# A change to a kernel

A Trainium2 kernel in raw Bass. Each change is traced through the code before it is run; then its result is given, and at the end why.

## The inputs

From the reference program:

~~~python
D_MODEL = 1024
BATCH = 1
SEQ = 256
DEPTH = 1
DEC_BATCH = 1
DEC_SEQ = 64
PAST_LEN = 128
CHUNK = 64
QBLOCK = 128
GLA_HEADS = 4
GLA_DK = D_MODEL // 8
GLA_DV = D_MODEL // 4
GLA_LOW_RANK = 16
GLA_TAU = 16.0
SB_HEADS = 16
SB_DH = D_MODEL // SB_HEADS
N_GROUPS = 4
EXPERTS_PER_GROUP = 8
N_EXPERTS = N_GROUPS * EXPERTS_PER_GROUP
TOP_K_IN_GROUP = 2
EXPERT_FF = D_MODEL // 2
DEEPNORM_ALPHA = (2.0 * DEPTH) ** 0.25
DEEPNORM_BETA = (8.0 * DEPTH) ** -0.25
LN_EPS = 1e-5
GLA_QK = GLA_HEADS * GLA_DK
GLA_V = GLA_HEADS * GLA_DV
SB_W = SB_HEADS * SB_DH
IN_SPLITS = (GLA_QK, GLA_QK, GLA_V, GLA_V, GLA_LOW_RANK, SB_W, SB_W, SB_W, D_MODEL, D_MODEL)
IN_WIDTH = sum(IN_SPLITS)
IN_OFFSETS = tuple(int(o) for o in np.cumsum(IN_SPLITS)[:-1])
kernel_name = "streaming_gla_stickbreak_hmoe"
~~~

The reference program's inputs, by name, type and shape:

~~~text
x_prompt: float32 [1, 256, 1024]
x_sample: float32 [1, 64, 1024]
cache_sb_k: float32 [1, 1, 128, 16, 64]
cache_sb_v: float32 [1, 1, 128, 16, 64]
state_gla: float32 [1, 1, 4, 128, 256]
c_prompt: float32 [1, 1024]
c_sample: float32 [1, 1024]
w_cond: float32 [1, 1024, 6144]
b_cond: float32 [1, 6144]
w_in: float32 [1, 1024, 8208]
w_gla_a2: float32 [1, 16, 512]
b_gla_a: float32 [1, 512]
gla_norm_g: float32 [1, 4, 256]
w_branch_a: float32 [1, 1024, 1024]
w_branch_b: float32 [1, 1024, 1024]
w_out: float32 [1, 1024, 1024]
ln1_g: float32 [1, 1024]
ln1_b: float32 [1, 1024]
w_group: float32 [1, 1024, 4]
b_group: float32 [1, 4]
w_router: float32 [1, 1024, 32]
b_router: float32 [1, 32]
w_exp_gate: float32 [1, 32, 1024, 512]
w_exp_up: float32 [1, 32, 1024, 512]
w_exp_down: float32 [1, 32, 512, 1024]
ln2_g: float32 [1, 1024]
ln2_b: float32 [1, 1024]
~~~

## The kernel

This version passes the check below. Parts that the changes do not touch are left out, as marked.

~~~python
from contextlib import ExitStack
import concourse.bass as bass
from concourse import mybir
F32 = mybir.dt.float32
F32R = mybir.dt.float32r
BF16 = mybir.dt.bfloat16
I32 = mybir.dt.int32
ALU = mybir.AluOpType
ACT = mybir.ActivationFunctionType
AXX = mybir.AxisListType.X
P = 128
D = 1024
KT = D // P
SEQ, DSEQ, PAST = 256, 64, 128
T = SEQ + DSEQ
TR = (128, 128, 64)
TC = (slice(0, 128), slice(128, 256), slice(256, 320))
GH, DK, DV = 4, 128, 256
SH, SD = 16, 64
RANK = 16
# ... lines 21 to 23 left out
FT = FF // P
# ... lines 25 to 30 left out
SLOTS = 64
OVER = (2 * T) // SLOTS
ROUNDS = -(-T // SLOTS) - 1
CB = 512
CW = KT * CB
DENSE_RING = 2
HI_SLOT, COND_SLOT = 2, 3
RING = 9
LAST_ORDER = (0, 2, 1)
LEVELS = 8
# ... lines 41 to 46 stand in the diff
    def chunk(matrix, col, slot=None):
        if slot is None:
            slot = sum(c[2] < DENSE_RING for c in chunks) % DENSE_RING
        chunks.append((matrix, col, slot))
    def cond(c, slot=None):
        chunk("cond", c * CB, slot)
        groups.append(("cr", c, "act", len(chunks) - 1))
        turns.append(("ct", c, "act", None))
    def turned():
        groups.extend(turns)
# ... lines 57 to 79 left out
    for name, first in (("ga", 2048), ("gta", 6160), ("gtb", 7184)):
        for i in range(KT):
            project(name, i, "in", first)
            if n % 3 == 1:
                cond(4 + n // 3, COND_SLOT)
# ... lines 85 to 90 left out
GROUPS, DENSE = projection_groups()
ND = len(DENSE)
PROJ_BANKS = 3
PROJECTIONS = [n for n, g in enumerate(GROUPS) if g[0] not in EXTRA + ("lra",)]
def group_index(name, i):
    return [g[:2] for g in GROUPS].index((name, i))
def taken_count(upto, engine):
    return sum(g[2] == engine for g in GROUPS[:upto + 1])
def build(nc, a, out):
    ctx = ExitStack()
    with ctx:
        def sb(name, shape, dt=F32, stack=ctx):
            return stack.enter_context(nc.sbuf_tensor(name, shape, dt))
        def sem(name):
            return ctx.enter_context(nc.semaphore(name))
        ident = sb("ident", [P, P])
# ... lines 107 to 122 left out
        cols = sb("cols", [P, 72])
# ... lines 124 to 128 left out
        mv = sb("mv", [P, 12, 2])
        rstd = sb("rstd", [P, 12])
# ... lines 131 to 134 left out
        w_lo = [sb(f"w_lo{i}", [P, KT, CB], F32R, s0_) for i in range(DENSE_RING)]
        w_hi = sb("w_hi", [P, KT, CB], F32R, s0_)
        s0_.close()
        ring = [sb(f"ring{i}", [P, CW]) for i in range(DENSE_RING + 1)]
# ... lines 139 to 151 left out
        s1_.close()
        mtmp = sb("mtmp", [P, 2, 512], F32, s1)
        mtmp_s = sb("mtmp_s", [DSEQ, GH, DSEQ], F32, s1)
# ... lines 155 to 158 left out
        s1_.close()
# ... lines 160 to 165 left out
        ab = [sb(f"ab{i}", [P, 512], F32, s1) for i in range(2)]
        s1_ = ExitStack()
        sp_lo = [sb(f"sp_lo{i}", [P, 512], F32R, s1_) for i in range(2)]
        s1_.close()
        sp_ = [sb(f"sp{i}", [P, 512], F32, s1) for i in range(2)]
        wgt = [sb(f"wgt{i}", [P, 512], F32, s1) for i in range(2)]
        s1_ = ExitStack()
        w_lra_lo = sb("w_lra_lo", [P, KT, RANK], F32R, s1_)
        s1_.close()
        w_lra = sb("w_lra", [P, KT, RANK], F32, s1)
        crow = sb("crow", [P, P], F32, s1)
        lraT = ab[1][0:32, 0:T]
        wa2 = sp_[1][0:32, :]
        rows = ab[0][:, 0:P]
        xt = vb
        xn = on
        ck = wgt
        ke = pd[0]
        htmp = [pd[k % 2][:, k // 2, :] for k in range(KT)]
        vtmp = [sp_[0][:, 0:T], ab[0][:, 0:T]]
        ob_hi, ob_lo = h_hi, h_lo1
        ket = la
        s1.close()
        s2 = ExitStack()
        s2_ = ExitStack()
        m_hi = sb("m_hi", [P, KT, T], F32R, s2_)
        m_lo = sb("m_lo", [P, KT, T], F32R, s2_)
        s2_.close()
# ... lines 194 to 199 left out
        cond_slot = sb("cond_slot", [P, CW], F32, s2_)
# ... lines 201 to 203 left out
        s2_.close()
        oa_lo = sb("oa_lo", [P, KT, T], F32R, s2)
        kbtok = sb("kbtok", [P, 3, D], F32, s2)
        s2.close()
# ... lines 208 to 211 left out
        s3.close()
        ring += [sb(f"ring{i}", [P, CW]) for i in range(DENSE_RING + 1, RING)]
# ... lines 214 to 241 left out
        s4.close()
        xrow = [sb(f"xrow{i}", [P, CB]) for i in range(3)]
        xg = hf[:, 1, 0:CB].rearrange("p (q c s) -> p q c s", q=4, c=2)
        gs = hf[:, 0, 0:FF]
        ystage = [sb(f"ystage{i}", [P, CB]) for i in range(3)]
        he = sb("he", [P, FT, SLOTS])
        diag = ystage[1]
        lgT = ystage[0][0:NG + E, 0:T]
        comb = [ring[3 + t // 2][:, (t % 2) * 2 * D:(t % 2 + 1) * 2 * D] for t in range(3)]
        ln2 = ring[5][:, 0:2 * D].rearrange("p (a d) -> p a d", a=2)
        ybuf = nc.dram_tensor("expert_rows", [4 * T, CB], F32, kind="Internal").ap()
        hbuf = nc.dram_tensor("expert_inputs", [2 * T, CB], F32, kind="Internal").ap()
        bank = [ctx.enter_context(nc.psum_tensor(f"bank{i}", [P, 512], F32)) for i in range(8)]
        names = """const_ready rows_in x_in lra_in misc_in vecs_in x1_in cols_t silu_ready mod_ready xn_ready xn_t xt_ready
            h_dve h_act h_pool hi_ready lo_ready lra_hi lra_lo h_moved ob_hi_ready ob_lo_ready cond_in
            proj_ready taken_act taken_dve xla_ps la_ready b_ps b_ready dec_ready exp_ready pd_ready lev_ps
            lev_taken lev_added kd_ready ke_ready ke_t ket_ready st_ps st_ready qe_ready go_ps go_ready ck_t
            ck_ready z_ready l_ready sp_ready rest_ready w_ready o_ready o_taken kb_t kb_tok on_ready on_t
            oa_ready oa_hi_ready oa_lo_ready sig_ready m_ready m_hi_ready m_lo_ready gm_t gm_added norm_ready
            norm_t hf_out gathered0 gathered1 gathered2 sidx_ready h2_dve h2_act lgt_ps lgt_ready lg_ps lg_ready ex_in ex_out rank_in rank_ps hb_t hb_ready
            flag_ready xr_ps pick_ready plan_ps plan_ready gfr_in gfr_ps gf_ready onehot_ready
            xg_t xg_ready gu_ps gs_ready hrow_ready he_t he_ready down_ps ys_ready scattered0
            scattered1 scattered2 index_ps weighted summed_pool gated_pool comb_in0 comb_in1 comb_in2 vcol_ready
            pcol_ready fin_ready stored act_chain dve_chain pool_chain gla_stored rstd_ready nrm_sum pe_passed
            pool_passed""".split()
        S = {n: sem(n) for n in names}
        chunk_in = [sem(f"chunk_in{i}") for i in range(RING)]
        class Chain:
            def __init__(self, eng, s):
                self.eng, self.s, self.n = eng, s, 0
            def add(self, ins):
                self.n += 1
                return ins.then_inc(self.s, 1)
            def done(self):
                self.eng.wait_ge(self.s, self.n)
# ... lines 277 to 289 stand in the diff
               "out": a["w_out"][0]}
        block = ctx.enter_context(nc.Block())
        @block.sync
        def _(sp):
            def expert_chunk(e, q, slot):
                s = chunk_in[slot]
                dst = ring[slot]
                if q < 2:
                    w = (a["w_exp_gate"], a["w_exp_up"])[q][0]
                    src = w[bass.ds(e, 1)].rearrange("e (p k) n -> p (e k n)", k=KT)
                    sp.dma_start(dst[:, :], src).then_inc(s, 16)
                else:
                    src = a["w_exp_down"][0][bass.ds(e, 1)].rearrange("e (p f) n -> p (e f n)", f=FT)
                    sp.dma_start(dst[:, :], src).then_inc(s, 16)
            sp.dma_start(rows[0:8, :], a["c_prompt"].rearrange("a (k p) -> (a k) p", p=P)).then_inc(S["rows_in"], 16)
# ... lines 305 to 310 stand in the diff
                    return group_index("ga", 0)
# ... lines 312 to 317 stand in the diff
                if slot == COND_SLOT and len(before) == 1:
# ... lines 319 to 326 stand in the diff
            expert_chunk(1, 2, 8)
            for q in range(3):
                sp.wait_ge(*consumed(max(n for n in range(ND) if DENSE[n][2] == q) if q < DENSE_RING else ND - 1))
                expert_chunk(0, q, q)
            sp.wait_ge(S["stored"], 32)
            sp.wait_ge(*consumed(ND - 1))
            expert_chunk(1, 0, 6)
            sp.wait_ge(S["gm_t"], 6)
            expert_chunk(2, 1, 4)
            expert_chunk(2, 2, 5)
            sp.wait_ge(S["hb_t"], 6)
            expert_chunk(2, 0, 3)
            with sp.Fori(0, E // 3 - 1) as it:
                for r in range(3):
                    for q in range(3):
                        sp.wait_ge(S[USED[q]], it * 3 + (r + 1))
                        expert_chunk(it * 3 + (3 + r), q, base(r) + q)
            for e in (30, 31):
                for q in range(3):
                    sp.wait_ge(S[USED[q]], e - 2)
                    expert_chunk(e, q, base(e) + q)
            sp.wait_ge(S["plan_ready"], 1)
            n_over = sp.value_load(plan_i[0:1, 2 * OVER:2 * OVER + 1], min_val=0, max_val=OVER)
            with sp.If(n_over > 0):
                with sp.Fori(0, n_over) as i:
                    e = sp.value_load(plan_i[0:1, bass.ds(i, 1)], min_val=0, max_val=E - 1)
                    for q in range(3):
                        sp.wait_ge(S[USED[q]], i + E)
                        expert_chunk(e, q, q)
                sp.nop()
            with sp.Else():
                sp.nop()
        @block.gpsimd
        def _(pool):
# ... lines 361 to 365 left out
            ch.add(pool.memset(ident[:, :], 0.0))
            ch.add(pool.memset(eps_col[:, :], EPS))
            ch.add(pool.memset(lraT, 1.0))
            ch.add(pool.memset(mv[:, :, :], 1.0))
            ch.add(pool.memset(silu_c[:, :, :], 0.0))
            select(ident[:, :], [[-1, P]], 0, 1, 1.0, ALU.not_equal)
            ch.done()
            pool.nop().then_inc(S["const_ready"], 1)
# ... lines 374 to 395 left out
            def iota(dst, width, pattern, base, cm):
# ... lines 397 to 399 left out
                ch.add(pool.tensor_copy(dst, iota_i[:, 0:width]))
# ... lines 401 to 407 left out
            ch.add(pool.memset(vb[DSEQ:P, 2, :], 0.0))
# ... lines 409 to 422 left out
            pool.nop().then_inc(S["const_ready"], 1)
            def rest(upto):
                while rests[0] < min(upto, len(PROJECTIONS)):
                    n = rests[0]
                    slot, c = DENSE[GROUPS[PROJECTIONS[n]][3]][2], slice((n % 4) * P, (n % 4 + 1) * P)
                    raw = ring[slot][:, :].rearrange("p (k n) -> p k n", k=KT)
                    pool.wait_ge(S["hi_ready"], n + 1)
                    pool.tensor_tensor(w_lo[slot][:, :, c], raw[:, :, c], w_hi[:, :, c].bitcast(F32), ALU.subtract)\
# ... lines 431 to 434 left out
            pool.tensor_tensor(w_lra_lo[:, :, :], w_lra[:, :, :], w_lra_hi[:, :, :].bitcast(F32), ALU.subtract)\
                .then_inc(S["lra_lo"], 1)
            for k in range(1, KT, 2):
                pool.wait_ge(S["h_act"], k // 2 + 1)
                pool.tensor_tensor(h_lo1[:, k, :], htmp[k], h_hi[:, k, :].bitcast(F32), ALU.subtract)\
# ... lines 440 to 455 left out
            pool.dma_start(x1[:, 0:2, :], a["x_prompt"][0].rearrange("(t p) d -> p t d", p=P)).then_inc(S["x1_in"], 16)
            pool.dma_start(x1[0:64, 2, :], a["x_sample"][0]).then_inc(S["x1_in"], 16)
            rest(PROJECTIONS.index(group_index("ba", 0)) + 3)
            pool.dma_start(w_route[:, :, 0:NG], a["w_group"][0].rearrange("(k p) n -> p k n", p=P)).then_inc(S["x1_in"], 16)
            pool.dma_start(w_route[:, :, NG:NG + E], a["w_router"][0].rearrange("(k p) n -> p k n", p=P)).then_inc(S["x1_in"], 16)
            rest(PROJECTIONS.index(group_index("ba", 0)) + 4)
            pool.dma_start(b_route[0:NG, :], a["b_group"].rearrange("a n -> n a")).then_inc(S["x1_in"], 16)
            pool.dma_start(b_route[NG:NG + E, :], a["b_router"].rearrange("a n -> n a")).then_inc(S["x1_in"], 16)
            rest(PROJECTIONS.index(group_index("out", 0)))
            pool.dma_start(ln1[:, 0, :], a["ln1_g"][0].partition_broadcast(P)).then_inc(S["vecs_in"], 16)
            pool.dma_start(ln1[:, 1, :], a["ln1_b"][0].partition_broadcast(P)).then_inc(S["vecs_in"], 16)
            rest(len(PROJECTIONS))
            def gather(n, r, b, before):
                pool.wait_ge(S["sidx_ready"], n + 1)
                if before:
# ... lines 471 to 501 left out
            pool.dma_start(ln2[:, 0, :], a["ln2_g"][0].partition_broadcast(P)).then_inc(S["vecs_in"], 16)
            pool.dma_start(ln2[:, 1, :], a["ln2_b"][0].partition_broadcast(P)).then_inc(S["vecs_in"], 16)
# ... lines 504 to 521 left out
                    .then_inc(S[f"comb_in{t}"], 16)
            pool.wait_ge(S["weighted"], 3)
            y1 = comb[1][:, 0:D]
            pool.tensor_tensor(y1, y1, comb[1][:, D:2 * D], ALU.add).then_inc(S["summed_pool"], 1)
            pool.wait_ge(S["summed_pool"], 1)
            pool.tensor_tensor(y1, y1, gf_rows[:, 0, :], ALU.mult).then_inc(S["gated_pool"], 1)
        @block.scalar
        def _(act):
            ch = Chain(act, S["act_chain"])
            X = nc.scalar
# ... lines 532 to 538 stand in the diff
            X.activation(silu_c[:, :, 0:2], bank[7][:, 0:16].rearrange("p (g k) -> p k g", g=2), ACT.Silu).then_inc(S["silu_ready"], 1)
            g = [0]
            def take(name, i):
                n = g[0]
                assert GROUPS[n][:2] == (name, i)
                src = bank[n % PROJ_BANKS]
                act.wait_ge(S["proj_ready"], n + 1)
                if name == "cr":
                    ins = X.activation(crow[:, :], src[:, 0:P], ACT.Copy)
                elif name == "ct":
                    ins = X.activation(mod[:, 4 * i:4 * i + 4, :], src[:, 0:P].rearrange("p (m c) -> p m c", c=32)[:, :, 0:2],
                                       ACT.Copy)
                elif name == "lra":
                    ins = X.activation(lraT[0:RANK, :], src[0:RANK, 0:T], ACT.Copy)
                elif name == "qa":
                    ins = X.activation(qa[:, i, :], src[:, 0:T], ACT.Copy, scale=DK ** -0.5)
                elif name == "qb":
                    ins = X.activation(qb[:, i, :], src[:, 0:T], ACT.Copy, scale=SD ** -0.5)
                elif name == "ka":
                    ins = X.activation(ka[:, i, :], src[:, 0:T], ACT.Copy)
                elif name == "kb":
                    ins = X.activation(kb[:, i, 0:T], src[:, 0:T], ACT.Copy)
                elif name in ("va", "vb"):
                    ins = X.activation(vtmp[i % 2], src[:, 0:T], ACT.Copy)
                elif name in ("vat", "vbt"):
                    dst = va if name == "vat" else vb
                    X.activation(dst[:, 0:2, i * P:i * P + P], src[:, 0:2 * P].rearrange("p (t d) -> p t d", t=2), ACT.Copy)
                    ins = X.activation(dst[0:64, 2, i * P:i * P + P], src[0:64, 2 * P:3 * P], ACT.Copy)
                else:
                    dst = {"ga": ga, "gta": gta, "gtb": gtb}[name]
                    ins = X.activation(dst[:, i, :], src[:, 0:T], ACT.Copy)
                ins.then_inc(S["taken_act"], 1)
# ... lines 571 to 573 left out
            def extras():
                while GROUPS[g[0]][0] in EXTRA:
                    take(*GROUPS[g[0]][:2])
            def deviation(i0, n):
                X.activation(rstd[:, i0:i0 + n], mv[:, i0:i0 + n, 1], ACT.Sqrt, bias=eps_col[:, 0:1])\
                    .then_inc(S["rstd_ready"], 1)
            act.wait_ge(S["nrm_sum"], 1)
            deviation(0, 3)
            def take_cond(order):
                for c in order:
# ... lines 584 to 590 stand in the diff
                    ch.add(X.activation(htmp[k][:, c], htmp[k][:, c], ACT.Identity, bias=mod[:, k, g_:g_ + 1],
                                        scale=mod[:, KT + k, g_:g_ + 1]))
                ch.done()
                X.activation(h_hi[:, k, :], htmp[k], ACT.Copy).then_inc(S["h_act"], 1)
            act.wait_ge(S["xt_ready"], 10)
            act.wait_ge(S["mod_ready"], 1)
            modulate(1)
            modulate(3)
            take_cond(COND_ORDER[2:4])
            act.wait_ge(S["mod_ready"], 2)
            modulate(5)
            modulate(7)
            act.dma_start(s0[:, :, :], a["state_gla"][0, 0].rearrange("h k v -> k h v")).then_inc(S["misc_in"], 16)
            def high(n):
                if n >= len(PROJECTIONS):
                    return
                i = GROUPS[PROJECTIONS[n]][3]
                c = slice((n % 4) * P, (n % 4 + 1) * P)
                act.wait_ge(*arrived(i))
                if n >= 4:
                    act.wait_ge(S["proj_ready"], PROJECTIONS[n - 4] + 1)
                raw = ring[DENSE[i][2]][:, :].rearrange("p (k n) -> p k n", k=KT)
                X.activation(w_hi[:, :, c], raw[:, :, c], ACT.Copy).then_inc(S["hi_ready"], 1)
            for n in range(3):
                high(n)
            act.dma_start(cv[:, :], a["cache_sb_v"][0, 0].rearrange("s h d -> s (h d)")).then_inc(S["misc_in"], 16)
            act.dma_start(ck[0][:, :], a["cache_sb_k"][0, 0].rearrange("s h d -> s (h d)")[:, 0:512]).then_inc(S["misc_in"], 16)
            act.dma_start(ck[1][:, :], a["cache_sb_k"][0, 0].rearrange("s h d -> s (h d)")[:, 512:D]).then_inc(S["misc_in"], 16)
# ... lines 619 to 641 left out
            for i, (name, j) in enumerate(second):
# ... lines 643 to 646 left out
                if i == 19:
                    act.wait_ge(S["lev_ps"], LEVELS + 1)
                    for h in range(GH):
                        X.activation(pd[0][:, h, 0:SEQ], bt[:, h, 0:SEQ], ACT.Exp, scale=-1.0, bias=bt[:, h, SEQ - 1:SEQ])
                        X.activation(pd[0][:, h, SEQ:T], bt[:, h, SEQ:T], ACT.Exp, scale=-1.0, bias=bt[:, h, T - 1:T])
                        last = X.activation(pd[1][:, h, 0:DSEQ], bt[:, h, SEQ:T], ACT.Exp)
# ... lines 653 to 660 left out
            for p in range(2):
                act.wait_ge(S["st_ready"], p + 3)
                act.dma_start(out["gla_state_sample"][0, 0].rearrange("h k v -> k h v")[:, 2 * p:2 * p + 2, :],
                              ab[p][:, :].rearrange("p (h v) -> p h v", h=2)).then_inc(S["gla_stored"], 16)
            act.wait_ge(S["nrm_sum"], 2)
            deviation(0, 12)
            def soft(h):
                b = ab[h % 2]
# ... lines 669 to 694 left out
            assert GROUPS[g[0]][0] == "bb"
            first = PROJECTIONS.index(g[0])
            act.wait_ge(S["proj_ready"], g[0])
            for j in range(KT):
                act.wait_ge(S["o_taken"], j + 1)
                X.activation(ob_hi[:, j, :], obT[:, j, :], ACT.Copy).then_inc(S["ob_hi_ready"], 1)
# ... lines 701 to 706 left out
            for j in range(KT):
# ... lines 708 to 710 left out
                X.activation(oa_hi[:, j, :], ga[:, j, :], ACT.Copy).then_inc(S["oa_hi_ready"], 1)
# ... lines 712 to 714 left out
            for j in range(KT):
# ... lines 716 to 719 left out
                X.activation(m_hi[:, j, :], gta[:, j, :], ACT.Copy).then_inc(S["m_hi_ready"], 1)
# ... lines 721 to 731 left out
            def modulated_rows(n):
                t, c = divmod(n, 2)
                act.wait_ge(S["hb_t"], n + 1)
                dst = hf[0:TR[t], t, :].rearrange("r (b p q) -> r p b q", b=2, q=4)[:, 64 * c:64 * c + 64]
                X.activation(dst, bank[5 + n % 3][0:TR[t], :].rearrange("r (p b q) -> r p b q", b=2, q=4), ACT.Copy)\
# ... lines 737 to 758 left out
            def rows_out(n, b, before):
                act.wait_ge(S["down_ps"], n + 1)
                if before is not None:
                    act.wait_ge(S[f"scattered{b}"], before * 16)
                X.activation(ystage[b][:, :], bank[3][:, :], ACT.Copy).then_inc(S["ys_ready"], 1)
            def step(n, b, before):
                silu(n)
                rows_out(n, b, before)
# ... lines 767 to 785 left out
            for t in range(3):
                m = TR[t]
                act.wait_ge(S[f"comb_in{t}"], 16)
                for k in range(2 if t == 1 else 1):
                    y = comb[t][0:m, k * D:k * D + D]
                    X.activation(y, y, ACT.Copy, scale=wts[0:m, k, t:t + 1]).then_inc(S["weighted"], 1)
# ... lines 792 to 794 left out
            for i, t in enumerate(LAST_ORDER):
                act.wait_ge(S["fin_ready"], i + 1)
                dst = out["y_prompt"][0][t * P:t * P + P, :] if t < 2 else out["y_sample"][0]
                act.dma_start(dst, x1[0:TR[t], t, :]).then_inc(S["stored"], 16)
            act.wait_ge(S["stored"], 16 * 5)
        @block.tensor
        def _(pe):
            mm = nc.tensor.matmul
            cur = [0]
            def chunk():
                while DENSE[cur[0]][0] != "cond":
                    cur[0] += 1
                i = cur[0]
                pe.wait_ge(*arrived(i))
                cur[0] += 1
# ... lines 810 to 815 stand in the diff
                n = g[0]
                if n >= PROJ_BANKS:
                    who = GROUPS[n - PROJ_BANKS][2]
                    pe.wait_ge(S["taken_act" if who == "act" else "taken_dve"], taken_count(n - PROJ_BANKS, who))
                return bank[n % PROJ_BANKS]
            def close(ins):
                g[0] += 1
                ins.then_inc(S["proj_ready"], 1)
            def cond_rows():
                w = chunk()
                b = free_bank()
                for k in range(KT):
                    for m in range(4):
                        last = mm(b[32 * m:32 * m + 32, 0:P], silu_c[:, k, :], w[:, k, m * P:m * P + P], start=(k == 0),
                                  stop=(k == KT - 1), skip_group_check=True)
                close(last)
            def cond_turn():
# ... lines 833 to 839 stand in the diff
                    {"cr": cond_rows, "ct": cond_turn}.get(name, lambda: value_turn(name, i))()
            def value_turn(name, i):
                pe.wait_ge(S["taken_act"], taken_count(group_index(name[:2], i), "act"))
                b = free_bank()
                for t in range(3):
                    last = nc.tensor.transpose(b[0:TR[t], t * P:t * P + P], vtmp[i % 2][:, TC[t]], ident[:, :])
                close(last)
            pe.wait_ge(S["silu_ready"], 1)
            cond_rows()
            cond_turn()
            pe.wait_ge(S["xn_ready"], 3)
# ... lines 851 to 862 stand in the diff
                cond_turn()
            def three(b, c, hi, lo, x_hi, x_lo, first=False):
                for k in range(KT):
                    if first:
                        pe.wait_ge(S["h_pool" if k % 2 else "h_dve"], k // 2 + 1)
                    mm(b, hi[:, k, c], x_hi[:, k, :], start=(k == 0), stop=False)
                    mm(b, hi[:, k, c], x_lo[:, k, :], start=False, stop=False)
                    last = mm(b, lo[:, k, c], x_hi[:, k, :], start=False, stop=(k == KT - 1))
                return last
            def feat(x_hi, x_lo):
# ... lines 873 to 875 left out
                close(three(b[:, 0:T], slice((n % 4) * P, (n % 4 + 1) * P), w_hi, w_lo[DENSE[GROUPS[g[0]][3]][2]], x_hi, x_lo))
            pe.wait_ge(S["lra_lo"], 1)
            b = free_bank()
            close(three(b[0:RANK, 0:T], slice(0, RANK), w_lra_hi, w_lra_lo, h_hi, h_lo1, first=True))
# ... lines 880 to 882 left out
            pe.wait_ge(S["const_ready"], 2)
# ... lines 884 to 892 left out
            for h in range(GH):
                b = bank[3 + h]
                hs = slice(h * DK, h * DK + DK)
# ... lines 896 to 930 left out
            for t in range(3):
                n = TR[t]
                for h in range(GH):
                    last = nc.tensor.transpose(bank[3 + t][0:n, h * P:h * P + P], ke[:, h, TC[t]], ident[:, :])
                last.then_inc(S["ke_t"], 1)
            pe.wait_ge(S["misc_in"], 64)
            for j in range(KT):
                last = nc.tensor.transpose(bank[6 + j // 4][:, (j % 4) * P:(j % 4 + 1) * P],
                                           ck[j // 4][:, (j % 4) * P:(j % 4 + 1) * P], ident[:, :])
# ... lines 940 to 942 left out
            for p in range(2):
                b = bank[6 + p]
                for h in (2 * p, 2 * p + 1):
                    c = slice((h % 2) * DV, (h % 2 + 1) * DV)
                    hv = slice(h * DV, h * DV + DV)
# ... lines 948 to 950 left out
            for p in range(2):
                b = bank[3 + p]
                for h in (2 * p, 2 * p + 1):
                    c = slice((h % 2) * DV, (h % 2 + 1) * DV)
# ... lines 955 to 958 left out
            for n in range(6):
# ... lines 960 to 967 left out
                for h in (2 * p, 2 * p + 1):
                    c = slice((h % 2) * DV, (h % 2 + 1) * DV)
                    hv = slice(h * DV, h * DV + DV)
# ... lines 971 to 975 left out
                    else:
                        mm(b[0:64, c], acc[0:64, 2, h, 0:64], va[0:64, 2, hv], start=True, stop=False)
                        last = mm(b[0:64, c], pd[1][:, h, 0:DSEQ], s0[:, h, :], start=False, stop=True)
                last.then_inc(S["go_ps"], 1)
            def scores(j):
                heads = [(bank[4 + h % 4], slice(64 * (h % 2), 64 * (h % 2) + 64)) for h in (2 * j, 2 * j + 1)]
# ... lines 982 to 1005 left out
            def attend(j):
                b = bank[3]
                heads = [(slice(64 * (h % 2), 64 * (h % 2) + 64), slice(h * SD, h * SD + SD), wgt[h % 2])
# ... lines 1009 to 1037 left out
            def turn_keys(n):
# ... lines 1039 to 1044 left out
                for j in range(4):
                    last = nc.tensor.transpose(b[0:TR[t], j * P:j * P + P], kb[:, 4 * c + j, TC[t]], ident[:, :])
# ... lines 1047 to 1050 left out
            for i in range(KT):
# ... lines 1052 to 1068 left out
                for t in range(3):
                    n = TR[t]
                    last = nc.tensor.transpose(bank[3 + i % 2][:, TC[t]], on[0:n, t, i * P:i * P + P], ident[0:n, 0:n])
# ... lines 1072 to 1079 left out
            for n in range(6):
# ... lines 1081 to 1085 left out
                for j in range(4):
                    last = nc.tensor.transpose(b[0:TR[t], j * P:j * P + P], gmT[:, 4 * c + j, TC[t]], ident[:, :])
                last.then_inc(S["gm_t"], 1)
            def turn_modulated(n):
# ... lines 1090 to 1093 left out
                for j in range(4):
                    last = nc.tensor.transpose(b[0:TR[t], j * P:j * P + P], h2T[:, 4 * c + j, TC[t]], ident[:, :])
                last.then_inc(S["hb_t"], 1)
            def turn_norm(t):
# ... lines 1098 to 1101 left out
                for c in range(2):
                    for j in range(4):
                        k = 4 * c + j
                        last = nc.tensor.transpose(bank[NORM_BANKS[t][c]][:, j * P:j * P + m],
                                                   x2n[0:m, t, k * P:k * P + P], ident[0:m, 0:m])
# ... lines 1107 to 1112 left out
            pe.wait_ge(S["x1_in"], 96)
# ... lines 1114 to 1127 left out
            for t in range(3):
                nc.tensor.transpose(bank[1][0:TR[t], 40 * t:40 * t + NG + E], lgT[:, TC[t]], ident[0:NG + E, 0:NG + E])\
# ... lines 1130 to 1152 left out
            def turn_rows(n, b, uses):
# ... lines 1154 to 1157 left out
                for q in range(4):
                    last = nc.tensor.transpose(bank[2][:, q * P:q * P + P], quarters[:, q, :], ident[:, :])
                last.then_inc(S["xg_t"], 1)
            def gate_up(n, s, turn):
                pe.wait_ge(S["xg_ready"], n + 1)
                pe.wait_ge(chunk_in[s], turn(s))
                pe.wait_ge(chunk_in[s + 1], turn(s + 1))
                for k in range(KT):
                    for q in range(2):
                        last = mm(bank[1][64 * q:64 * q + 64, :], xg[:, k % 4, k // 4, :],
                                  ring[s + q][:, k * FF:k * FF + FF], start=(k == 0), stop=(k == KT - 1),
                                  skip_group_check=True)
                last.then_inc(S["gu_ps"], 1)
            def turn_hidden(n):
# ... lines 1172 to 1175 left out
                for f in range(FT):
                    last = nc.tensor.transpose(bank[6][:, f * SLOTS:(f + 1) * SLOTS], quarters[:, f, :],
                                               ident[0:SLOTS, 0:SLOTS])
                last.then_inc(S["he_t"], 1)
            def down(n, s, turn):
                pe.wait_ge(S["he_ready"], n + 1)
                pe.wait_ge(chunk_in[s + 2], turn(s + 2))
                if not isinstance(n, int) or n:
                    pe.wait_ge(S["ys_ready"], n)
                for f in range(FT):
                    for c in range(2):
                        last = mm(bank[3][64 * c:64 * c + 64, :], he[:, f, :],
                                  ring[s + 2][:, f * D + c * CB:f * D + c * CB + CB], start=(f == 0),
# ... lines 1189 to 1228 left out
        @block.vector
        def _(dve):
            V = nc.vector
            ch = Chain(dve, S["dve_chain"])
            def tile_stats(i0, src, n):
                for c in range(2):
                    ch.add(V.bn_stats(stats[0:n, i0, 6 * c:6 * c + 6], src[:, c * 512:c * 512 + 512]))
                ch.done()
                return V.bn_aggr(mv[0:n, i0, :], stats[0:n, i0, :])
            def reciprocal(n, i0, count):
                r, q, h = (a_[:, i0:i0 + count] for a_ in (rstd, newton, half_var))
                dve.wait_ge(S["rstd_ready"], n)
                ch.add(V.tensor_scalar(h, mv[:, i0:i0 + count, 1], EPS, -0.5, ALU.add, ALU.mult))
                ch.add(V.reciprocal(r, r))
                ch.done()
                if count == 1:
                    ch.add(V.tensor_scalar(q, r, r, h, ALU.mult, ALU.mult))
                else:
                    ch.add(V.tensor_tensor(q, r, r, ALU.mult))
                    ch.done()
                    ch.add(V.tensor_tensor(q, q, h, ALU.mult))
                ch.done()
                ch.add(V.scalar_tensor_tensor(out=r, in0=q, scalar=1.5, in1=r, op0=ALU.add, op1=ALU.mult))
                ch.done()
            dve.wait_ge(S["const_ready"], 1)
            dve.wait_ge(S["x_in"], 32)
            for t in range(3):
# ... lines 1256 to 1262 stand in the diff
                V.tensor_scalar(xn[0:n, t, :], xt[0:n, t, :], mv[0:n, t, 0:1], rstd[0:n, t:t + 1], ALU.subtract,
                                ALU.mult).then_inc(S["xn_ready"], 1)
            def take_mod(first, n):
                ch.done()
                for g_ in range(2):
                    ch.add(V.tensor_tensor(mod[:, first:first + n, g_], mod[:, first:first + n, g_],
                                           cols[:, 16 + first:16 + first + n], ALU.add))
                ch.done()
                V.tensor_scalar(mod[:, 32:40, :], mod[:, 32:40, :], 1.0, None, ALU.add).then_inc(S["mod_ready"], 1)
            for i in range(4):
                dve.wait_ge(S["xn_t"], i + 1)
                for r in range(2):
                    V.tensor_copy(pd[r][:, i, 0:SEQ], bank[3 + i][:, r * SEQ:r * SEQ + SEQ]).then_inc(S["xt_ready"], 1)
            dve.wait_ge(S["xn_t"], 5)
            for r in range(2):
                V.tensor_copy(pd[r][:, :, SEQ:T], bank[7][:, r * SEQ:r * SEQ + SEQ].rearrange("p (i c) -> p i c", i=4))\
                    .then_inc(S["xt_ready"], 1)
            dve.wait_ge(S["xt_ready"], 10)
            for j in range(2):
                dve.wait_ge(S["taken_act"], taken_count(group_index("ct", 2 + j), "act"))
                ch.done()
                for first in (4 * j, KT + 4 * j):
                    ch.add(V.tensor_tensor(mod[:, first:first + 4, :], mod[:, first:first + 4, :],
                                           cols[:, 16 + first:20 + first].unsqueeze(2).to_broadcast([P, 4, 2]), ALU.add))
                ch.done()
                first = KT + 4 * j
                V.tensor_scalar(mod[:, first:first + 4, :], mod[:, first:first + 4, :], 1.0, None, ALU.add)\
                    .then_inc(S["mod_ready"], 1)
                dve.wait_ge(S["mod_ready"], j + 1)
                for k in (4 * j, 4 * j + 2):
                    for g_, c in ((0, slice(0, SEQ)), (1, slice(SEQ, T))):
# ... lines 1294 to 1298 left out
                    V.tensor_tensor(h_lo1[:, k, :], htmp[k], h_hi[:, k, :].bitcast(F32), ALU.subtract)\
                        .then_inc(S["h_dve"], 1)
            for t in range(3):
                n = TR[t]
                dve.wait_ge(S["exp_ready"], t + 1)
                V.scalar_tensor_tensor(out=la[0:n, t, :], in0=bank[3 + t][0:n, :], scalar=0.0, in1=la[0:n, t, :],
                                       op0=ALU.min, op1=ALU.subtract).then_inc(S["la_ready"], 1)
# ... lines 1306 to 1316 left out
            def log_decay(n):
# ... lines 1318 to 1321 left out
                V.tensor_tensor(dl, mid.to_broadcast(list(bl.shape)), bl, ALU.subtract)
                V.tensor_tensor(dr, br, mid.to_broadcast(list(br.shape)), ALU.subtract).then_inc(S["dec_ready"], 1)
# ... lines 1324 to 1328 left out
            def masked(n):
# ... lines 1330 to 1336 left out
                for t in range(2):
                    dst = acc[:, t, :, :] if n == 0 else mtmp[:, t, :].rearrange("p (h t) -> p h t", h=GH)
                    last = V.tensor_tensor(dst, bank[3 + t][:, :].rearrange("p (h t) -> p h t", h=GH),
                                           mask.to_broadcast([P, GH, P]), ALU.mult)
                if n < 7:
                    dst = acc[0:64, 2, :, 0:64] if n == 0 else mtmp_s[:, :, :]
                    last = V.tensor_tensor(dst, bank[5][0:64, 0:256].rearrange("p (h t) -> p h t", h=GH),
                                           levels[0:64, n, 0:64].unsqueeze(1).to_broadcast([64, GH, 64]), ALU.mult)
                last.then_inc(S["lev_taken"], 1)
            dve.wait_ge(S["const_ready"], 2)
# ... lines 1347 to 1360 left out
            ch.add(V.tensor_copy(total[:, :], pd[1][:, :, DSEQ - 1]))
            ch.done()
            V.tensor_tensor(pd[1][:, :, 0:DSEQ], pd[1][:, :, 0:DSEQ], qa[:, :, SEQ:T], ALU.mult).then_inc(S["qe_ready"], 1)
# ... lines 1364 to 1372 left out
            for p in range(2):
                dve.wait_ge(S["st_ps"], 3 + p)
                for h in (2 * p, 2 * p + 1):
                    last = V.scalar_tensor_tensor(out=ab[p][:, (h % 2) * DV:(h % 2 + 1) * DV], in0=s0[:, h, :], scalar=total[:, h:h + 1],
                                                  in1=bank[3 + p][:, (h % 2) * DV:(h % 2 + 1) * DV], op0=ALU.mult, op1=ALU.add)
                last.then_inc(S["st_ready"], 1)
            for n in range(6):
# ... lines 1380 to 1383 left out
                for h in range(2):
                    ins = V.bn_stats(stats[0:m, 4 * t + 2 * p + h, 0:6], bank[5 + n % 3][0:m, h * DV:h * DV + DV])
                ins.then_inc(S["go_ready"], 1)
# ... lines 1387 to 1391 left out
            for i in range(12):
                m = TR[i // 4]
                ch.add(V.bn_aggr(mv[0:m, i, :], stats[0:m, i, 0:6]))
            ch.done()
            ch.add(V.tensor_tensor(mv[:, :, 0], mv[:, :, 0], mv[:, :, 0], ALU.mult))
            ch.done()
            V.tensor_tensor(mv[:, :, 1], mv[:, :, 1], mv[:, :, 0], ALU.add).then_inc(S["nrm_sum"], 1)
            def soft_sum(h):
# ... lines 1400 to 1402 left out
                sp, hi = sp_[h % 2][:, :], sp_hi[h % 2][:, :]
                ch.add(V.scalar_tensor_tensor(out=sp, in0=bank[4 + h % 4][:, :], scalar=0.0, in1=ab[h % 2][:, :],
                                              op0=ALU.max, op1=ALU.add))
                ch.done()
                ch.add(V.tensor_copy(hi, sp))
                ch.done()
                V.tensor_tensor(sp_lo[h % 2][:, :], sp, hi.bitcast(F32), ALU.subtract).then_inc(S["sp_ready"], 1)
# ... lines 1410 to 1414 left out
            for i in range(SH + 2):
                if i < SH:
                    soft_sum(i)
                if i == 2:
                    reciprocal(2, 0, 12)
                    for n in range(12):
# ... lines 1421 to 1423 left out
                        last = V.tensor_scalar(v, v, rstd[0:m, n:n + 1], None, ALU.mult)
# ... lines 1425 to 1432 left out
            for j in range(KT):
                dve.wait_ge(S["ob_hi_ready"], j + 1)
                V.tensor_tensor(ob_lo[:, j, :], obT[:, j, :], ob_hi[:, j, :].bitcast(F32), ALU.subtract)\
# ... lines 1436 to 1443 left out
            def diagonals(n):
                g_, c = divmod(n, 2)
                V.tensor_tensor(diag[:, :].rearrange("p (j i) -> p j i", j=4), ident[:, :].unsqueeze(1).to_broadcast([P, 4, P]),
                                mod[:, 40 + 4 * c:44 + 4 * c, g_].unsqueeze(2).to_broadcast([P, 4, P]), ALU.mult)\
                    .then_inc(S["gfr_in"], 1)
            def oa_rest(j):
                dve.wait_ge(S["oa_hi_ready"], j + 1)
                V.tensor_tensor(oa_lo[:, j, :], ga[:, j, :], oa_hi[:, j, :].bitcast(F32), ALU.subtract)\
                    .then_inc(S["oa_lo_ready"], 1)
            def m_rest(j):
                dve.wait_ge(S["m_hi_ready"], j + 1)
                V.tensor_tensor(m_lo[:, j, :], gta[:, j, :], m_hi[:, j, :].bitcast(F32), ALU.subtract)\
# ... lines 1456 to 1463 left out
            for j in range(KT):
# ... lines 1465 to 1473 left out
                V.scalar_tensor_tensor(out=ga[:, j, :], in0=bank[3 + j % 2][:, 0:T], scalar=cols[:, 64 + j:65 + j],
# ... lines 1475 to 1480 left out
            for j in range(KT):
                n = g0 + KT + j
                dve.wait_ge(S["proj_ready"], n + 1)
                ins = V.tensor_tensor(gta[:, j, :], bank[n % PROJ_BANKS][:, 0:T], gta[:, j, :], ALU.mult)
                ins.then_inc(S["taken_dve"], 1)
# ... lines 1486 to 1490 left out
            dve.wait_ge(S["mod_ready"], 3)
            for j in range(KT):
                n = g0 + 2 * KT + j
                src = bank[n % PROJ_BANKS]
                dve.wait_ge(S["proj_ready"], n + 1)
                V.tensor_scalar(gmT[:, j, 0:SEQ], src[:, 0:SEQ], mod[:, 16 + j, 0:1], None, ALU.mult)
                V.tensor_scalar(gmT[:, j, SEQ:T], src[:, SEQ:T], mod[:, 16 + j, 1:2], None, ALU.mult)\
                    .then_inc(S["taken_dve"], 1)
            dve.wait_ge(S["x1_in"], 96)
# ... lines 1500 to 1509 left out
            def affine(t, n, vec):
                m = TR[t]
                v = x1[0:m, t, :]
                ch.add(V.scalar_tensor_tensor(out=v, in0=v, scalar=mv[0:m, t, 0:1], in1=vec[0:m, 0, :],
                                              op0=ALU.subtract, op1=ALU.mult))
                reciprocal(n, t, 1)
                return V.scalar_tensor_tensor(out=v, in0=v, scalar=rstd[0:m, t:t + 1], in1=vec[0:m, 1, :],
# ... lines 1517 to 1521 left out
            def normed(t, n):
                m = TR[t]
                reciprocal(n, 3 + t, 1)
                V.tensor_scalar(x2n[0:m, t, :], x1[0:m, t, :], mv[0:m, 3 + t, 0:1], rstd[0:m, 3 + t:4 + t],
                                ALU.subtract, ALU.mult).then_inc(S["norm_ready"], 1)
            residual(0)
            residual(1)
            dve.wait_ge(S["vecs_in"], 32)
# ... lines 1530 to 1549 left out
            def op(ins):
                ch.add(ins)
# ... lines 1552 to 1562 left out
            V.tensor_tensor(r4[0][:, :, :], gl, wide(r1[:, 0, :], NG), ALU.subtract).then_inc(S["ex_in"], 1)
            op(V.tensor_scalar(r4[2][:, :, :], r4[3][:, :, :], 1.0, -NEG, ALU.subtract, ALU.mult))
# ... lines 1565 to 1573 left out
            V.tensor_tensor(r1[:, 4, :], r1[:, 2, :], r1[:, 1, :], ALU.subtract).then_inc(S["ex_in"], 1)
# ... lines 1575 to 1593 left out
            def one_hots(n, e, shift):
# ... lines 1595 to 1598 left out
                src = pos[:, :, bass.ds(e, 1)].rearrange("p t e -> p (t e)")
                if shift is None:
                    V.tensor_copy(pcol[:, :], src).then_inc(S["pcol_ready"], 1)
                else:
                    V.tensor_scalar(pcol[:, :], src, shift, None, ALU.subtract).then_inc(S["pcol_ready"], 1)
# ... lines 1604 to 1678 left out
            dve.wait_ge(S["vecs_in"], 64)
            for i, t in enumerate(LAST_ORDER):
                affine(t, 9 + i, ln2).then_inc(S["fin_ready"], 1)
_INS = ['x_prompt', 'x_sample', 'cache_sb_k', 'cache_sb_v', 'state_gla', 'c_prompt', 'c_sample', 'w_cond', 'b_cond',
        'w_in', 'w_gla_a2', 'b_gla_a', 'gla_norm_g', 'w_branch_a', 'w_branch_b', 'w_out', 'ln1_g', 'ln1_b', 'w_group',
        'b_group', 'w_router', 'b_router', 'w_exp_gate', 'w_exp_up', 'w_exp_down', 'ln2_g', 'ln2_b']
_OUTS = [("y_prompt", (1, SEQ, D)), ("y_sample", (1, DSEQ, D)), ("sb_k_prompt", (1, 1, SEQ, SH, SD)),
         ("sb_v_prompt", (1, 1, SEQ, SH, SD)), ("gla_state_prompt", (1, 1, GH, DK, DV)),
         ("sb_k_sample", (1, 1, DSEQ, SH, SD)), ("sb_v_sample", (1, 1, DSEQ, SH, SD)),
# ... lines 1688 to 1703 left out
~~~

## The check

Each version is built for the chip and then run in the instruction-level simulator with its race detector on. The run must end, and the outputs must be finite and agree with the reference within bounds. A version can fail by a data race, a semaphore race, a deadlock, NaN or inf, wrong values, a read of memory that it has not written, or a refusal by the build. The simulator fills memory that was never written with NaN and refuses most reads of bytes that still belong to an earlier tile.

## Change 1, to the kernel above

~~~diff
--- before.py
+++ after.py
@@ -41,6 +41,7 @@
 NORM_BANKS = ((3, 4), (1, 2), (3, 4))
 NORM_ORDER = (0, 1, 3, 2, 4, 5)
 COND_ORDER = (0, 2, 1, 3)
+IN_PARTS = 8
 EXTRA = ("cr", "ct", "vat", "vbt")
 def projection_groups():
     groups, chunks, turns = [], [], []
@@ -277,13 +278,17 @@
         def consumed(i):
             return S["proj_ready"], max(n for n, g in enumerate(GROUPS) if g[3] == i) + 1
         USED = ("gu_ps", "gu_ps", "down_ps")
+        def loads(slot, upto):
+            return sum(IN_PARTS if c[0] == "in" else 1 for c in DENSE[:upto] if c[2] == slot)
+        def spread(block):
+            return block.rearrange("r (i e) -> r e i", i=IN_PARTS)
         def arrived(i):
             slot = DENSE[i][2]
-            return (S["cond_in"] if slot == COND_SLOT else chunk_in[slot]), 16 * sum(c[2] == slot for c in DENSE[:i + 1])
+            return (S["cond_in"] if slot == COND_SLOT else chunk_in[slot]), 16 * loads(slot, i + 1)
         def base(e):
             return 3 * (-e % 3)
         def expert_use(s, turn):
-            before = sum(c[2] == s for c in DENSE) if s <= HI_SLOT else 0
+            before = loads(s, ND) if s <= HI_SLOT else 0
             return 16 * (before + turn + 1)
         USES = [len(range(b, E, 3)) for b in range(3)]
         SRC = {"cond": a["w_cond"][0], "in": a["w_in"][0], "ba": a["w_branch_a"][0], "bb": a["w_branch_b"][0],
@@ -305,6 +310,10 @@
             sp.dma_start(rows[8:16, :], a["c_sample"].rearrange("a (k p) -> (a k) p", p=P)).then_inc(S["rows_in"], 16)
             sp.dma_start(rows[16:64, :], a["b_cond"].rearrange("a (k p) -> (a k) p", p=P)).then_inc(S["rows_in"], 16)
             sp.dma_start(rows[64:72, :], a["gla_norm_g"].rearrange("a h (j p) -> (a h j) p", p=P)).then_inc(S["rows_in"], 16)
+            def rows_apart(dst, c0, c1, signal):
+                src = SRC["in"].rearrange("(k i e) n -> i e k n", k=KT, i=IN_PARTS)
+                for i in range(IN_PARTS):
+                    sp.dma_start(dst[i::IN_PARTS], src[i][:, :, c0:c1]).then_inc(signal, 16)
             def freed(i):
                 before = [n for n in range(i) if DENSE[n][2] == DENSE[i][2]]
                 if DENSE[i][2] == COND_SLOT and len(before) == 1:
@@ -312,6 +321,8 @@
                 return consumed(before[-1])[1] if before else 0
             for i in sorted(range(ND), key=freed):
                 name, c0, slot = DENSE[i]
+                if i == 4:
+                    rows_apart(w_lra[:, :, :], 3072, 3088, S["lra_in"])
                 before = [n for n in range(i) if DENSE[n][2] == slot]
                 if before:
                     sp.wait_ge(*consumed(before[-1]))
@@ -319,8 +330,11 @@
                     sp.wait_ge(S["go_ps"], 6)
                     sp.wait_ge(S["st_ready"], 4)
                 src = SRC[name].rearrange("(k p) n -> p k n", p=P)[:, :, c0:c0 + CB]
-                dst = cond_slot if slot == COND_SLOT else ring[slot]
-                sp.dma_start(dst[:, :].rearrange("p (k n) -> p k n", k=KT), src).then_inc(arrived(i)[0], 16)
+                dst = (cond_slot if slot == COND_SLOT else ring[slot])[:, :].rearrange("p (k n) -> p k n", k=KT)
+                if name == "in":
+                    rows_apart(dst, c0, c0 + CB, arrived(i)[0])
+                else:
+                    sp.dma_start(dst, src).then_inc(arrived(i)[0], 16)
             sp.wait_ge(S["proj_ready"], group_index("bb", KT - 1) + 1)
             sp.wait_ge(S["on_t"], KT)
             expert_chunk(1, 1, 7)
@@ -532,7 +546,6 @@
             act.dma_start(xt[:, 0:2, :], a["x_prompt"][0].rearrange("(t p) d -> p t d", p=P)).then_inc(S["x_in"], 16)
             act.dma_start(xt[0:64, 2, :], a["x_sample"][0]).then_inc(S["x_in"], 16)
             act.wait_ge(S["const_ready"], 1)
-            act.dma_start(w_lra[:, :, :], a["w_in"][0].rearrange("(k p) n -> p k n", p=P)[:, :, 3072:3088]).then_inc(S["lra_in"], 16)
             act.dma_start(wa2[0:RANK, :], a["w_gla_a2"][0]).then_inc(S["lra_in"], 16)
             act.dma_start(wa2[RANK:RANK + 1, :], a["b_gla_a"]).then_inc(S["lra_in"], 16)
             act.wait_ge(S["cols_t"], 1)
@@ -584,7 +597,7 @@
                     take("cr", c)
                     take("ct", c)
             take_cond(COND_ORDER[0:2])
-            act.wait_ge(S["lra_in"], 48)
+            act.wait_ge(S["lra_in"], 16 * IN_PARTS + 32)
             X.activation(w_lra_hi[:, :, :], w_lra[:, :, :], ACT.Copy).then_inc(S["lra_hi"], 1)
             def modulate(k):
                 for g_, c in ((0, slice(0, SEQ)), (1, slice(SEQ, T))):
@@ -810,6 +823,7 @@
                 return (cond_slot if DENSE[i][2] == COND_SLOT else ring[DENSE[i][2]])[:, :].rearrange("p (k n) -> p k n", k=KT)
             pe.wait_ge(S["const_ready"], 1)
             pe.wait_ge(S["rows_in"], 64)
+            nc.tensor.transpose(bank[7][:, 72:144], spread(rows[0:72, :]), ident[0:72, 0:72])
             nc.tensor.transpose(bank[7][:, 0:72], rows[0:72, :], ident[0:72, 0:72]).then_inc(S["cols_t"], 1)
             g = [0]
             def free_bank():
@@ -833,7 +847,7 @@
                 n = max(i for i in range(g[0]) if GROUPS[i][0] == "cr")
                 pe.wait_ge(S["taken_act"], taken_count(n, "act"))
                 b = free_bank()
-                close(nc.tensor.transpose(b[:, 0:P], crow[:, :], ident[:, :]))
+                close(nc.tensor.transpose(b[:, 0:P], spread(crow[:, :]) if GROUPS[n][1] < 4 else crow[:, :], ident[:, :]))
             def extras():
                 while GROUPS[g[0]][0] in EXTRA:
                     name, i = GROUPS[g[0]][:2]
@@ -851,12 +865,12 @@
             for k in range(KT):
                 for t in range(2):
                     c = (k % 2) * SEQ + t * P
-                    last = nc.tensor.transpose(bank[3 + k // 2][:, c:c + P], xn[:, t, k * P:k * P + P], ident[:, :])
+                    last = nc.tensor.transpose(bank[3 + k // 2][:, c:c + P], spread(xn[:, t, k * P:k * P + P]), ident[:, :])
                 if k % 2:
                     last.then_inc(S["xn_t"], 1)
             for k in range(KT):
                 c = (k % 2) * SEQ + (k // 2) * DSEQ
-                last = nc.tensor.transpose(bank[7][:, c:c + DSEQ], xn[0:DSEQ, 2, k * P:k * P + P], ident[0:DSEQ, 0:DSEQ])
+                last = nc.tensor.transpose(bank[7][:, c:c + DSEQ], spread(xn[0:DSEQ, 2, k * P:k * P + P]), ident[0:DSEQ, 0:DSEQ])
             last.then_inc(S["xn_t"], 1)
             for c in COND_ORDER[1:]:
                 cond_rows()
@@ -1256,7 +1270,9 @@
                 last = tile_stats(t, xt[0:TR[t], t, :], TR[t])
             last.then_inc(S["nrm_sum"], 1)
             dve.wait_ge(S["silu_ready"], 1)
-            ch.add(V.tensor_copy(cols[:, :], bank[7][:, 0:72]))
+            for c in (slice(0, 16), slice(32, 72)):
+                ch.add(V.tensor_copy(cols[:, c], bank[7][:, c]))
+            ch.add(V.tensor_copy(cols[:, 16:32], bank[7][:, 88:104]))
             reciprocal(1, 0, 3)
             for t in range(3):
                 n = TR[t]
~~~

### Trace

1. The hunks in order.
- `IN_PARTS = 8`, a constant.
- `loads` and `spread` are added; `arrived` and `expert_use` now count through `loads` (semaphores `chunk_in`, `cond_in`).
- `rows_apart` is added on the sync queue: eight DMAs, each into `dst[i::8]`.
- At `i == 4` the sync queue loads `w_lra` (semaphore `lra_in`).
- "in" chunks go through `rows_apart`; other chunks keep one DMA.
- The scalar queue loses its `w_lra` DMA; its wait goes from 48 to `16 * IN_PARTS + 32`.
- PE gets one more transpose into `bank[7][:, 72:144]`; `crow` for c < 4 and the `xn` transposes read through `spread`.
- DVE fills `cols` from three pieces of bank 7.

2. Does the weight permutation match the activation permutation? Source: `"(k i e) n -> i e k n"` with k=8, i=8, so e=16. Row k*128 + i*16 + e goes to partition i + 8e, because `dst[i::8]` lists partitions i, i+8, ..., i+120 (16 of them). First trip, i=0: rows 0..15 of each k on partitions 0, 8, ..., 120. Middle, i=3, e=2: row 50 on partition 19. Last, i=7, e=15: row 127 on partition 127. `spread` views columns as `"r (i e) -> r e i"`: position e*8+i reads column i*16+e. Position 19 (e=2, i=3) reads column 50. The two agree for every k, since k stays the tile index on both sides.

3. DMA shapes: `src[i][:, :, c0:c1]` is [16, 8, 512]; `dst[i::8]` of [128, 8, 512] is [16, 8, 512]. For `w_lra` both are [16, 8, 16]. The step of 8 partitions sits in dim 0 of the SBUF side. The Trainium skill's DMA page says the partition comes from dim 0 only and that later dims must not step partitions; here they do not. The one-row-step rule of its SBUF page is for compute engines, and no compute operand steps partitions. The last dim is contiguous, and 16 rows by 8 runs is far below the descriptor limit.

4. Which users of `h` or its modulation remain in natural order? `modulate` reads `mod[:, k, ...]` and `mod[:, KT + k, ...]`, columns 0..15. These come from cond chunks 0..3, four columns each (`mod[:, 4 * i:4 * i + 4, :]`). `spread(crow) if GROUPS[n][1] < 4` permutes exactly those. The lookup `n` is the latest "cr", and `GROUPS[n][1]` is c. In the printed start, each `cond_rows()` is followed by `cond_turn()`, so n is that c. Chunks 4 and up stay natural, which `gmT` and `take_mod` need.

5. Biases: `mod[first]` for first 0..15 adds `cols[:, 16 + first]`, that is columns 16..31. The new copy takes `bank[7][:, 88:104]`, which is 72+16 to 72+32 of the spread transpose: the right sixteen. Columns 0:16 and 32:72 stay natural. `silu_c` reads `bank[7][:, 0:16]`, natural, and "cond" weights still load by `"(k p) n -> p k n"`; they agree.

6. All h consumers: `feat` and the low-rank `three`. The low-rank weights use `w_lra`, loaded by the same `rows_apart`, so they are permuted as well. `xn` is spread in both transpose loops, prompt and sample. `x1` and the norm statistics are in token rows and never transposed this way. "ba", "bb" and "out" use other activations and keep the old load. Contraction order changes only the summation order in fp32.

7. Are the spread operands legal? [128, 16, 8] with element steps 1 and 16 after the partition dim: within one row, partition dim untouched. The product has 128 output partitions, as before. For `rows[0:72, :]`, output [128, 72] against `ident[0:72, 0:72]`. Bank 7 bytes: 144 columns × 4 = 576, inside 2 KiB. The second transpose clears the bank's flag bits but not its data, per the PSUM page, and nothing accumulates here. So columns 72:144 survive.

8. Ordering on bank 7: `cols_t` is on the second transpose; matmuls complete in program order, so the first is done as well. Scalar waits `cols_t`, then gives `silu_ready`; DVE waits for that before its three copies, so there is no DVE/ACT collision. PE next writes bank 7 at the `xn` sample transposes, behind `xn_ready` 3. Before `xn_ready`, `reciprocal(1, 0, 3)` calls `ch.done()`, which covers all three `ch.add` copies. The bank is free by then, and `cols` is complete.

9. Semaphore counts. An "in" chunk now adds 128, others 16. `arrived(i)` waits 16 * `loads(slot, i + 1)`, the full sum for every load of that slot so far. A later chunk of the slot is issued only after `sp.wait_ge(*consumed(before[-1]))`, so partial counts of a later load cannot satisfy an earlier wait. The DMA page's warning about shared semaphores is met by the full total. Experts: `before = loads(s, ND)` for slots 0..2, so turn 0 waits for one more 16. The uses of chunk_in in the left-out lines are not visible; the visible waits go through `arrived` or `turn(s)`.

10. `lra_in`: 8*16 from sync plus 2*16 from scalar gives 160, and the wait is 8*16+32 = 160. Other waits on it in left-out lines are unseen.

11. Can the moved `w_lra` load deadlock? Scalar blocks at 160 after `take_cond(COND_ORDER[0:2])`. Sync reaches `i == 4` after every chunk with smaller `freed`, and the load is issued before chunk 4's own wait. `freed` for chunks 0..3 can depend only on earlier cond chunks. Suppose chunks 2 and 3 reuse slots 0 and 1: they wait for the rows of conds 0 and 2, `proj_ready` at 1 and 3. Those need scalar only for the `xt` loads, silu, `deviation(0, 3)` and the first conds, all ahead of the 160 wait. If the four use four slots, no wait stands in front. No cycle appears either way.

12. Who else touches `w_lra` bytes early? The old load waited for `const_ready` 1. Pool's memsets before that hit `ident`, `eps_col`, `lraT` (ab[1]), `mv` and `silu_c`, none of them `w_lra`. `w_lra_lo` shares its place but is written after `lra_hi`, hence after the load. The old load already ran beside the first cond loads, so an overlap with a slot filled then would have existed before as well; the new time is later but still ahead of `w_lra_hi`, its first printed reader.

13. Weighing: every permuted side has its partner, counts equal totals, and no new wait cycle shows. The riskiest new access is DVE's read of `bank[7][:, 88:104]`, closed by `cols_t` on the second in-order transpose through `silu_ready`. Remaining doubt lies in the builder's acceptance of strided transpose inputs and stepped partition slices, on which the Trainium skill does not say more. A pass is forecast.

Verdict before the run: it passes the check (chance of passing: 86 in 100).

### Result

The version was refused by the build.

~~~text
AssertionError: matmul: the stationary operand (lhsT) lowers to [[512, 72], [1, 16], [16, 8]], which must be a [K, M] pattern with exactly one free dimension (got 3 dims including the partition dim); slice or rearrange lhsT so its free dims merge (the compiler back end: "RHS AP can only have one free dimension")
  line 1717, in kernel: build(nc, args, outs)
  line 813, in build: @block.tensor
  line 826, in _: nc.tensor.transpose(bank[7][:, 72:144], spread(rows[0:72, :]), ident[0:72, 0:72])
~~~

## Why change 1 failed

Another version passed the same check. Against the failing version (the hunks that bear on the fault; 2 others are left out):

~~~diff
--- before.py
+++ after.py
@@ -178,6 +178,8 @@
         lraT = ab[1][0:32, 0:T]
         wa2 = sp_[1][0:32, :]
         rows = ab[0][:, 0:P]
+        bias_rows = ab[0][0:16, P:2 * P]
+        bias_spread = ab[0][0:16, 2 * P:3 * P]
         xt = vb
         xn = on
         ck = wgt
@@ -281,7 +283,7 @@
         def loads(slot, upto):
             return sum(IN_PARTS if c[0] == "in" else 1 for c in DENSE[:upto] if c[2] == slot)
         def spread(block):
-            return block.rearrange("r (i e) -> r e i", i=IN_PARTS)
+            return block.rearrange("r (e i) -> r i e", i=IN_PARTS)
         def arrived(i):
             slot = DENSE[i][2]
             return (S["cond_in"] if slot == COND_SLOT else chunk_in[slot]), 16 * loads(slot, i + 1)
@@ -557,7 +560,10 @@
                 src = bank[n % PROJ_BANKS]
                 act.wait_ge(S["proj_ready"], n + 1)
                 if name == "cr":
-                    ins = X.activation(crow[:, :], src[:, 0:P], ACT.Copy)
+                    if i < 4:
+                        ins = X.activation(spread(crow[:, :]), src[:, 0:P].rearrange("r (i e) -> r i e", i=IN_PARTS), ACT.Copy)
+                    else:
+                        ins = X.activation(crow[:, :], src[:, 0:P], ACT.Copy)
                 elif name == "ct":
                     ins = X.activation(mod[:, 4 * i:4 * i + 4, :], src[:, 0:P].rearrange("p (m c) -> p m c", c=32)[:, :, 0:2],
                                        ACT.Copy)
@@ -822,9 +828,10 @@
                 cur[0] += 1
                 return (cond_slot if DENSE[i][2] == COND_SLOT else ring[DENSE[i][2]])[:, :].rearrange("p (k n) -> p k n", k=KT)
             pe.wait_ge(S["const_ready"], 1)
-            pe.wait_ge(S["rows_in"], 64)
-            nc.tensor.transpose(bank[7][:, 72:144], spread(rows[0:72, :]), ident[0:72, 0:72])
-            nc.tensor.transpose(bank[7][:, 0:72], rows[0:72, :], ident[0:72, 0:72]).then_inc(S["cols_t"], 1)
+            pe.wait_ge(S["rows_in"], 80)
+            nc.tensor.transpose(bank[7][:, 0:72], rows[0:72, :], ident[0:72, 0:72])
+            pe.wait_ge(S["bias_ready"], 1)
+            nc.tensor.transpose(bank[7][:, 72:88], bias_spread, ident[0:16, 0:16]).then_inc(S["cols_t"], 1)
             g = [0]
             def free_bank():
                 n = g[0]
@@ -847,7 +854,7 @@
                 n = max(i for i in range(g[0]) if GROUPS[i][0] == "cr")
                 pe.wait_ge(S["taken_act"], taken_count(n, "act"))
                 b = free_bank()
-                close(nc.tensor.transpose(b[:, 0:P], spread(crow[:, :]) if GROUPS[n][1] < 4 else crow[:, :], ident[:, :]))
+                close(nc.tensor.transpose(b[:, 0:P], crow[:, :], ident[:, :]))
             def extras():
                 while GROUPS[g[0]][0] in EXTRA:
                     name, i = GROUPS[g[0]][:2]
@@ -865,12 +872,12 @@
             for k in range(KT):
                 for t in range(2):
                     c = (k % 2) * SEQ + t * P
-                    last = nc.tensor.transpose(bank[3 + k // 2][:, c:c + P], spread(xn[:, t, k * P:k * P + P]), ident[:, :])
+                    last = nc.tensor.transpose(bank[3 + k // 2][:, c:c + P], xn[:, t, k * P:k * P + P], ident[:, :])
                 if k % 2:
                     last.then_inc(S["xn_t"], 1)
             for k in range(KT):
                 c = (k % 2) * SEQ + (k // 2) * DSEQ
-                last = nc.tensor.transpose(bank[7][:, c:c + DSEQ], spread(xn[0:DSEQ, 2, k * P:k * P + P]), ident[0:DSEQ, 0:DSEQ])
+                last = nc.tensor.transpose(bank[7][:, c:c + DSEQ], xn[0:DSEQ, 2, k * P:k * P + P], ident[0:DSEQ, 0:DSEQ])
             last.then_inc(S["xn_t"], 1)
             for c in COND_ORDER[1:]:
                 cond_rows()
@@ -1264,6 +1271,8 @@
                 ch.done()
                 ch.add(V.scalar_tensor_tensor(out=r, in0=q, scalar=1.5, in1=r, op0=ALU.add, op1=ALU.mult))
                 ch.done()
+            dve.wait_ge(S["rows_in"], 80)
+            V.tensor_copy(spread(bias_spread), bias_rows.rearrange("r (i e) -> r i e", i=IN_PARTS)).then_inc(S["bias_ready"], 1)
             dve.wait_ge(S["const_ready"], 1)
             dve.wait_ge(S["x_in"], 32)
             for t in range(3):
@@ -1272,12 +1281,13 @@
             dve.wait_ge(S["silu_ready"], 1)
             for c in (slice(0, 16), slice(32, 72)):
                 ch.add(V.tensor_copy(cols[:, c], bank[7][:, c]))
-            ch.add(V.tensor_copy(cols[:, 16:32], bank[7][:, 88:104]))
+            ch.add(V.tensor_copy(cols[:, 16:32], bank[7][:, 72:88]))
             reciprocal(1, 0, 3)
             for t in range(3):
                 n = TR[t]
-                V.tensor_scalar(xn[0:n, t, :], xt[0:n, t, :], mv[0:n, t, 0:1], rstd[0:n, t:t + 1], ALU.subtract,
-                                ALU.mult).then_inc(S["xn_ready"], 1)
+                V.tensor_scalar(xn[0:n, t, :].rearrange("r (k e i) -> r k i e", k=KT, i=IN_PARTS),
+                                xt[0:n, t, :].rearrange("r (k i e) -> r k i e", k=KT, i=IN_PARTS),
+                                mv[0:n, t, 0:1], rstd[0:n, t:t + 1], ALU.subtract, ALU.mult).then_inc(S["xn_ready"], 1)
             def take_mod(first, n):
                 ch.done()
                 for g_ in range(2):
~~~

The builder stops at the first spread transpose: `nc.tensor.transpose(bank[7][:, 72:144], spread(rows[0:72, :]), ident[0:72, 0:72])`. The tensor page gives a transpose as `out = in.T @ identity`, so the data is the stationary operand. The failing `spread`, `"r (i e) -> r e i"`, makes 128 contiguous columns into e (step 1, count 16) outside i (step 16, count 8). With the row step 512 of `ab[0]` this is `[[512, 72], [1, 16], [16, 8]]`. The two free dimensions would merge only if the outer step were 16 × 8 = 128; it is 1. The rule that lhsT has exactly one free dimension comes from the message. The spread `crow` and `xn` transposes have the same shape of pattern and would likely be refused next (not run).

In the passing kernel these were plain column slices, one free dimension each. The repair moves the permutation to engines that write it beforehand: the new `spread` is a destination view for the scalar copy into `crow` and the vector copy into `bias_spread`, and the vector engine writes `xn` through `"r (k e i) -> r k i e"`. Position e*8+i still receives column i*16+e, and each of these transposes reads contiguous columns. That is a cure, not a silenced check.

On a chip. The build refuses this version, so no program exists and nothing reaches a chip.

The trace in hindsight. Step 7 went wrong. It wrote down "[128, 16, 8] with element steps 1 and 16 after the partition dim" and judged it legal because it stays "within one row, partition dim untouched". That tests the partition rule only. Whether a stationary operand may have two free dimensions was never asked, and the steps already written there show that they cannot merge.

Step 13 did name the doubt, "the builder's acceptance of strided transpose inputs", yet ranked the read of `bank[7][:, 88:104]` as riskiest and forecast a pass. The printed code gave a cue: every other printed transpose passes a plain slice or a `quarters[:, q, :]` style view, never a rearranged input with two free dimensions.

Step 12 also says the new `w_lra` load time "is later", which no printed line establishes. The permutation in step 2 and the counts in steps 9 and 10 recount correctly: 128 per "in" chunk, and 128 + 32 = 160.

To carry over. When a change permutes the columns of a matmul or transpose stationary operand through a view, write out its free dimensions and test whether they merge into one. If, in a plain (not DoubleRow) operand, both counts are above 1 and outer step ≠ inner step × inner count, this builder refuses it.
